# A change to a kernel

A Trainium2 kernel in raw Bass. Each change is traced through the code before it is run; then its result is given, and at the end why.

## The inputs

From the reference program:

~~~python
D_MODEL = 2048
BATCH = 1
SEQ = 256
DEPTH = 1
DEC_BATCH = 8
DEC_SEQ = 8
PAST_LEN = 2048
PAGE_SIZE = 128
HEAD_DIM = 64
ATTN_WIDTH = D_MODEL // 2
N_HEADS_A = ATTN_WIDTH // HEAD_DIM
N_KV_HEADS = 4
GQA = N_HEADS_A // N_KV_HEADS
KV_WIDTH = N_KV_HEADS * HEAD_DIM
CMP_BLOCK = 32
CMP_STRIDE = 16
SEL_BLOCK = 64
SEL_TOPK = 16
WINDOW = 512
SEL_Q_BLOCK = 32
WIN_Q_BLOCK = 128
NUM_BUCKETS = 32
MAX_DISTANCE = 128
SSM_WIDTH = D_MODEL // 4
SSM_GROUP = 16
SSM_GROUPS = SSM_WIDTH // SSM_GROUP
SSM_STATE = 64
GMLP_WIDTH = D_MODEL // 4
GMLP_GROUPS = 4
GMLP_GROUP_DIM = GMLP_WIDTH // GMLP_GROUPS
CHUNK = 128
MIX_WIDTH = ATTN_WIDTH + SSM_WIDTH + GMLP_WIDTH
IN_SPLITS = (ATTN_WIDTH, 6 * KV_WIDTH, 3 * N_HEADS_A, SSM_WIDTH, GMLP_WIDTH, GMLP_WIDTH)
IN_WIDTH = ATTN_WIDTH + 6 * KV_WIDTH + 3 * N_HEADS_A + SSM_WIDTH + 2 * GMLP_WIDTH
MOE_GROUPS = 4
EXPERTS_PER_GROUP = 4
N_EXPERTS = MOE_GROUPS * EXPERTS_PER_GROUP
INNER_TOP_K = 2
D_EXPERT = D_MODEL // 4
EPS = 1e-6
~~~

The reference program's inputs, by name, type and shape:

~~~text
x_prompt: float32 [1, 256, 2048]
x_sample: float32 [8, 8, 2048]
cache_kv_cmp: float32 [160, 1, 128, 4, 2, 64]
cache_kv_sel: float32 [160, 1, 128, 4, 2, 64]
cache_kv_win: float32 [8, 1, 512, 4, 2, 64]
state_ssm_re: float32 [8, 1, 32, 64]
state_ssm_im: float32 [8, 1, 32, 64]
page_table: int32 [8, 16]
rel_bias: float32 [32, 16]
norm_mix: float32 [1, 2048]
w_in: float32 [1, 2048, 4144]
qk_norm: float32 [1, 4, 64]
cmp_pos: float32 [1, 2, 32, 64]
cmp_w1: float32 [1, 2, 2048, 64]
cmp_w2: float32 [1, 2, 64, 64]
ssm_a_re: float32 [1, 32, 64]
ssm_a_im: float32 [1, 32, 64]
ssm_log_dt: float32 [1, 32]
ssm_b_re: float32 [1, 32, 64, 16]
ssm_b_im: float32 [1, 32, 64, 16]
ssm_c_re: float32 [1, 32, 16, 64]
ssm_c_im: float32 [1, 32, 16, 64]
ssm_d: float32 [1, 512]
ssm_glu_w: float32 [1, 512, 512]
ssm_glu_b: float32 [1, 512]
gmlp_norm: float32 [1, 512]
gmlp_ws: float32 [1, 4, 128, 128]
gmlp_bs: float32 [1, 4, 128]
out_norm: float32 [1, 2048]
w_out: float32 [1, 2048, 2048]
norm_ffn: float32 [1, 2048]
router_group_w: float32 [1, 2048, 4]
router_group_b: float32 [1, 4]
router_expert_w: float32 [1, 4, 2048, 4]
router_expert_b: float32 [1, 4, 4]
expert_w1: float32 [1, 16, 2048, 512]
expert_w3: float32 [1, 16, 2048, 512]
expert_w2: float32 [1, 16, 512, 2048]
~~~

## The kernel

This version passes the check below. Parts that the changes do not touch are left out, as marked.

~~~python
from contextlib import ExitStack
import numpy as np
import concourse.bass as bass
from concourse import mybir
F32 = mybir.dt.float32
F32R = mybir.dt.float32r
I32 = mybir.dt.int32
ALU = mybir.AluOpType
ACT = mybir.ActivationFunctionType
AX_X = mybir.AxisListType.X
P = 128
D = 2048
KT = D // P
SEQ, NB, NS = 256, 8, 8
NTS = NB * NS
# ... lines 16 to 21 left out
HD, NQ, NKV, G = 64, 16, 4, 4
AW, KVW = 1024, 256
WIN = 512
SELB, TOPK = 64, 16
NBLK = (PAST + NS + SELB - 1) // SELB
NC_S = (PAST - 32) // 16 + 1
NC_P = (SEQ - 32) // 16 + 1
# ... lines 29 to 43 left out
def constants():
# ... lines 45 to 47 left out
    c["ident"] = np.eye(P, dtype=f)
    c["by_pair"] = (p[:, None] == (p[None, :] % 16) * 8 + p[None, :] // 16).astype(f)
    dist = D0 - np.arange(LB)
    one = (bucket(dist)[None, :] == np.arange(32)[:, None]).astype(f)
# ... lines 52 to 79 left out
    at, off = {}, 0
    for k, a in c.items():
        pack[:a.shape[0], off:off + a.shape[1]] = a
        at[k] = (off, a.shape[0], a.shape[1])
# ... lines 84 to 93 left out
def view(ap, *dims):
    return bass.AP(ap.tensor, ap.offset, [list(ap.ap[0])] + [list(d) for d in dims])
# ... lines 96 to 100 left out
    def mark(self, ins):
        self.n += 1
        ins.then_inc(self.sem, 1)
        return self.n
    def wait(self, n=None):
        self.eng.wait_ge(self.sem, self.base + (self.n if n is None else n))
    def link(self, ins):
        self.mark(ins)
        self.wait()
# ... lines 110 to 118 left out
def split_turned_act(act, jobs, tmp, sems, high_T):
    turned, stored, high, low = sems
    for n, (t, k0) in enumerate(jobs):
# ... lines 122 to 125 left out
def split_turned_dve(dve, jobs, bank, tmp, gain, sems, high_T, low_T):
    turned, stored, high, low = sems
    def rest(n):
        t, k0 = jobs[n]
        x = slice(t * P, t * P + ROWS[t])
        dve.wait_ge(high, n + 1)
        split_low(dve, low_part(low_T, high_T, t, slice(k0, k0 + 4)), tmp[n % 2][:, :, :ROWS[t]], high_T[:, k0:k0 + 4, x]).then_inc(low, 1)
    for n, (t, k0) in enumerate(jobs):
# ... lines 134 to 141 left out
def phase_norm_in(nc, m, io):
    with ExitStack() as ctx:
# ... lines 144 to 150 left out
        tps = ctx.enter_context(nc.psum_tensor("norm_tps", [P, 4, 512], F32))
# ... lines 152 to 157 left out
        brow = ctx.enter_context(nc.sbuf_tensor("bias_row", [NQ, LB], F32))
# ... lines 159 to 162 left out
        C = m.const
        @block.sync
        def _(sp):
# ... lines 166 to 171 left out
            for name, rows in FEAT:
                o, _ = FEAT_AT[name]
                src = io[name]
                sp.dma_start(frow[o:o + rows, :], dram(src, 0, (P, rows), (1, P))).then_inc(feat_in, 16)
# ... lines 176 to 183 left out
        def _(dve):
# ... lines 185 to 189 left out
            dve.tensor_copy(brow[:, :512], tps[:NQ, 3, :]).then_inc(brow_ready, 1)
            dve.tensor_copy(brow[:, 512:], tps[:NQ, 0, P:P + LB - 512]).then_inc(brow_ready, 1)
            for t in range(3):
                r = ROWS[t]
                dve.wait_ge(rms_ready, t + 1)
                dve.reciprocal(rstd[:r, t:t + 1], rms[:r, t:t + 1]).then_inc(rstd_ready, 1)
# ... lines 196 to 201 left out
        def _(act):
            act.wait_ge(eps_set, 2)
            for t in range(3):
# ... lines 205 to 208 left out
                act.activation(junk[:r, :], x[:r, t, :], ACT.Square, accum_out=ssq[:r, t:t + 1]).then_inc(ssq_done, 1)
                act.wait_ge(ssq_done, t + 1)
                act.activation(rms[:r, t:t + 1], ssq[:r, t:t + 1], ACT.Sqrt, bias=m.eps[:r, :], scale=1.0 / D).then_inc(rms_ready, 1)
            split_turned_act(act, jobs, tmp, sems, m.hTh)
        @block.tensor
        def _(pe):
            pe.wait_ge(const_in, 16)
            pe.wait_ge(feat_in, 16 * len(FEAT))
            pe.transpose(tps[:, 0, :NFEAT], frow[:], C("ident")[:NFEAT, :NFEAT]).then_inc(feat_turned, 1)
# ... lines 218 to 220 left out
            pe.matmul(tps[:NQ, 3, :], m.tab[:], C("bias_onehot")[:, :512], start=True, stop=True)
            pe.matmul(tps[:NQ, 0, P:P + LB - 512], m.tab[:], C("bias_onehot")[:, 512:], start=True, stop=True).then_inc(bias_done, 1)
            for n in range(12):
# ... lines 224 to 228 left out
                for j in range(4):
                    k = 4 * q + j
                    mm = pe.transpose(tps[:, n % 2 + 1, j * P:j * P + r], h[:r, t, k * P:(k + 1) * P],
                                      C("ident")[:r, :r])
# ... lines 233 to 250 left out
def stream_pe(pe, z, acc, free_v, free_a):
    with pe.Fori(0, z.pairs) as i:
        for c in range(2):
            pe.wait_ge(free_v, i * 2 + (c + 1))
            pe.wait_ge(free_a, i * 2 + (c + 1))
            for q in range(4):
                pe.wait_ge(z.low, i * 8 + (4 * c + q + 1))
                for kk in range(4):
                    k = 4 * q + kk
                    for t in range(2):
                        x = slice(t * P, t * P + P)
# ... lines 262 to 303 left out
def phase_project(nc, m, io):
    with ExitStack() as ctx:
# ... lines 306 to 313 left out
        def _(sp):
            sp.dma_start(io["bias_rep"], dram(io["bias_rows"], D0 - 2 * P + 1, (0, P), (LB, NQ), (1, TRI))).then_inc(m.rep_out, 16)
# ... lines 316 to 350 left out
def compress_weights(sp, m, io):
# ... lines 352 to 357 left out
    for hh in range(2):
        sp.dma_start(m.qkcol[hh * HD:hh * HD + HD, :], dram(io["qk_norm"], 0, (1, HD), (HD, 4))).then_inc(m.cmp_w_in, 16)
NH = NQ + 2 * NKV
HEADS_IN = (3, 4, 5)
PROMPT = NB
class Sequence:
    def __init__(self, s, m):
        self.tiles = 8 if s < NB else 1
# ... lines 366 to 378 left out
        else:
            self.kc, self.vc = m.kc_p[:], m.vc_p[:]
def phase_compress(nc, m, io):
    kv_flat = NKV * 2 * HD
    with ExitStack() as ctx:
        sb = lambda n, sh: ctx.enter_context(nc.sbuf_tensor(n, sh, F32))
        psm = lambda n, sh: ctx.enter_context(nc.psum_tensor(n, sh, F32))
# ... lines 386 to 390 left out
        tps, zps, kps, vps = psm("cmp_tps", [P, 4, 512]), psm("cmp_zps", [P, 2, 512]), psm("cmp_kps", [P, 512]), psm("cmp_vps", [P, 512])
        n_ = lambda n: m.sem("cmp_" + n)
# ... lines 393 to 400 left out
        late_rows = (slice(HD, P), slice(0, HD))
        rows = (slice(0, HD), slice(HD, P))
# ... lines 403 to 424 left out
        def _(pe):
# ... lines 426 to 429 left out
            def turn(q, kv):
                for g in range(q.tiles):
                    out = bank(q.first[kv] + g)
                    for c in range(4):
                        h, j = divmod(4 * g + c, q.tiles)
                        pair = q.pages[:, j, (h * 2 + kv) * P:(h * 2 + kv + 1) * P]
                        mm = pe.transpose(out[:, c * P:(c + 1) * P], pair, m.const("by_pair"))
                    mm.then_inc(turned, 1)
            def turn_heads(q, t):
                r = ROWS[t]
                pe.wait_ge(pairs_ready, t + 1)
                for g in range(4):
                    out = bank(q.heads + g)
                    for c in range(3):
                        mm = pe.transpose(out[:, c * P:c * P + r], view(hw[:r, 2 * (3 * g + c), :], (1, P)), m.const("ident")[:r, :r])
# ... lines 445 to 456 left out
            def second_layer(s, q):
# ... lines 458 to 464 left out
                for hh in range(2):
                    mm = pe.matmul(view(kps[hh * HD:hh * HD + HD, :], (n, 2), (1, n)), m.w2[:HD, :],
                                   view(gel[:HD, hh * n:], (2 * n, 2), (1, n)), start=True, stop=True)
                mm.then_inc(made, 1)
            def key_sums(s, q):
                pe.wait_ge(squared, s + 1)
                pe.matmul(kps[:, :2 * q.blocks], m.const("half_ones"), ksq[:, :2 * q.blocks], start=True, stop=True).then_inc(sum_made, 1)
# ... lines 472 to 480 left out
            for s, q in enumerate(seqs):
# ... lines 482 to 504 left out
        def store_heads(eng, copy, q, t, me, sem):
            for g in range(4):
                n = q.heads + g
                if n % 2 == me:
                    eng.wait_ge(turned, n + 1)
                    copy(m.qkT[:, 3 * g:3 * g + 3, t * P:t * P + ROWS[t]], view(tps[:, n % 4, :], (P, 3), (1, ROWS[t]))).then_inc(sem, 1)
        @block.vector
        def _(dve):
            gain = m.qkcol[:, 1:2]
            v = Chain(dve, head_step)
            def add_halves(s, q, kv):
# ... lines 516 to 519 left out
                r = rows[kv]
# ... lines 521 to 528 left out
            def norm_keys(s, q):
                n = 2 * q.blocks
                dve.wait_ge(rooted, s + 1)
                dve.reciprocal(kinv[:, :n], kinv[:, :n]).then_inc(k_step, 1)
                dve.wait_ge(k_step, 2 * s + 1)
                dve.scalar_tensor_tensor(out=q.kc, in0=q.kc, scalar=gain, in1=kinv[:, :n], op0=ALU.mult, op1=ALU.mult).then_inc(k_step, 1)
            def head_squares(t):
# ... lines 536 to 539 left out
                v.link(dve.tensor_tensor(view(hw[:r, NQ, :], (NKV * HD, 2), (HD, NKV), (1, HD)), k, k, ALU.mult))
                dve.tensor_reduce(ssq[:r, t, :], hw[:r], AX_X, ALU.add).then_inc(head_sum, 1)
                dve.wait_ge(head_sum, t + 1)
            def head_pairs(t):
                r = ROWS[t]
                q = view(m.proj[:r, t, O_Q:], (HD, NQ), (1, HD))
# ... lines 546 to 548 left out
                v.link(dve.reciprocal(rstd[:r, t, :], rms[:r, t, :]))
                v.mark(dve.tensor_tensor(q, q, view(rstd[:r, t, :], (1, NQ), (0, HD)), ALU.mult))
                v.link(dve.tensor_tensor(k, k, view(rstd[:r, t, NQ:], (NKV, 2), (1, NKV), (0, HD)), ALU.mult))
                if t:
                    dve.wait_ge(turned, seqs[HEADS_IN[t - 1]].heads + 4)
                for p in range(2):
                    v.mark(dve.tensor_tensor(view(hw[:r, 8 * p, :], (HD, 2), (2 * HD, G), (1, HD)),
                                             view(m.proj[:r, t, O_Q + p * 512:], (G * HD, 2), (HD, G), (1, HD)),
                                             view(m.qkg[:r, 0, :], (0, 2), (0, G), (1, HD)), ALU.mult))
                v.link(dve.tensor_tensor(view(hw[:r, NQ, :], (KVW, 2), (HD, NKV), (1, HD)), k, gain_k, ALU.mult))
# ... lines 559 to 562 left out
            for s, q in enumerate(seqs):
# ... lines 564 to 584 left out
        def _(act):
            def move_half(s, q, kv):
# ... lines 587 to 589 left out
                act.copy(late[rows[kv], :NKV * q.hb], zps[late_rows[kv], kv, :NKV * q.hb]).then_inc(moved, 1)
            def gelus(s, q):
# ... lines 592 to 594 left out
                act.activation(gel[:, :NKV * q.blocks], pre[:, :NKV * q.blocks], ACT.Gelu_apprx_tanh, bias=posb[:]).then_inc(gelu, 1)
# ... lines 596 to 598 left out
            def root(s, q):
# ... lines 600 to 603 left out
                act.activation(kinv[:, :n], kps[:, :n], ACT.Sqrt, bias=m.eps[:], scale=1.0 / HD).then_inc(rooted, 1)
            def head_root(t):
                r = ROWS[t]
                act.wait_ge(head_sum, t + 1)
                act.activation(rms[:r, t, :], ssq[:r, t, :], ACT.Sqrt, bias=m.eps[:r, :], scale=1.0 / HD).then_inc(head_rooted, 1)
            act.wait_ge(pos_ready, 1)
            for s, q in enumerate(seqs):
# ... lines 611 to 633 left out
def load_sample_rows(eng, m, io, half, b, kv, wrows, wsem, rows, sem, turned=None, free=None):
    src = io["cache_kv_win"][bass.ds(b, 1)].rearrange("b l (t p) h k d -> k t p (b l h) d", p=P)[kv]
    if free is not None:
        eng.wait_ge(turned, free - 6)
    for t in range(half, 4, 2):
        eng.dma_start(view(wrows[:, t, :], (HD, NKV), (1, HD)), src[t]).then_inc(wsem[half], 16)
    for j in range(half, NPG, 2):
        if free is not None and j // 2 % 2 == 0 and j > 1:
            eng.wait_ge(turned, free - 6 + j // 4 * 2)
        r = eng.value_load(m.ptab[0:1, bass.ds(b * NPG + j, 1)], min_val=0, max_val=N_PHYS - 1)
        page = io["cache_kv_sel"][bass.ds(r, 1)].rearrange("n l p h k d -> k p (n l h) d")
        eng.dma_start(view(rows[:, j, :], (HD, NKV), (1, HD)), page[kv]).then_inc(sem[half], 16)
def phase_prompt_attention(nc, m, io):
    steps = [(t, h) for t in range(2) for h in range(NKV)]
# ... lines 648 to 657 stand in the diff
        S = ctx.enter_context(nc.psum_tensor("pa_S", [P, 4, 512], F32))
        X = ctx.enter_context(nc.psum_tensor("pa_X", [P, 512], F32))
        tps = ctx.enter_context(nc.psum_tensor("pa_tps", [P, 2, 512], F32))
        O = ctx.enter_context(nc.psum_tensor("pa_O", [P, 512], F32))
# ... lines 662 to 670 stand in the diff
        turned, stored, pv, o_read, v_step = n_("turned"), n_("stored"), n_("pv"), n_("o_read"), n_("v_step")
        dt_exp, v_arg, sin_made = n_("dt_exp"), n_("state_arg"), n_("state_sin")
        block = ctx.enter_context(nc.Block())
        def groups(t):
            return [(0, 0)] + [(br, kt) for br in (1, 2) for kt in range(t + 1)]
        first = [0]
        for t, h in steps:
            first.append(first[-1] + len(groups(t)))
        @block.sync
        def _(sp):
            sp.wait_ge(m.rep_out, 16)
            sp.dma_start(bias_tri[:], dram(io["bias_rep"], P - 1, (NQ * TRI - 1, P), (TRI, NQ), (1, 2 * P))).then_inc(tri_in, 16)
            sp.dma_start(io["gate_rows"], m.proj[:NTS, 2, O_GATE:O_GATE + 48]).then_inc(gate_out, 16)
            for i in range(NS):
                to = slice(i, P, NS)
                sp.dma_start(m.bias_win[to, :], dram(io["bias_rows"], NS - 1 - i, (LB, NQ), (1, WIN))).then_inc(bias_in, 16)
                sp.dma_start(near[to, :], dram(io["bias_rows"], D0 - i, (LB, NQ), (1, NS))).then_inc(bias_in, 16)
                sp.dma_start(m.bias_cmp[to, NC_S - 7:], dram(io["bias_rows"], D0 - 97 - i, (LB, NQ), (16, 7))).then_inc(bias_in, 16)
            sp.wait_ge(gate_out, 16)
            for i in range(NS):
                for br in range(3):
                    sp.dma_start(m.gate_s[i:P:NS, br, :],
                                 dram(io["gate_rows"], i * 48 + br * NQ, (1, NQ), (48 * NS, NB))).then_inc(gate_in, 16)
            load_late_inputs(sp, m, io)
            for t in range(3):
                r = ROWS[t]
                if t < 2:
                    for out, br in ((io["p_kv_sel"], 1), (io["p_kv_win"], 2)):
                        o = O_KV + br * kv_flat
                        m.store(sp, dram(out, t * P * kv_flat, (kv_flat, P), (1, kv_flat)), m.proj[:, t, o:o + kv_flat])
                else:
                    o = O_KV + kv_flat
                    m.store(sp, dram(io["s_kv_sel"], 0, (kv_flat, NTS), (1, kv_flat)), m.proj[:NTS, 2, o:o + kv_flat])
                    for b in range(NB):
                        m.store(sp, dram(io["s_kv_win"], (b * WIN + WIN - NS) * kv_flat, (kv_flat, NS), (1, kv_flat)),
                                m.proj[b * NS:b * NS + NS, 2, o + kv_flat:o + 2 * kv_flat])
            m.store(sp, dram(io["s_kv_win"], 0, (WIN * kv_flat, NB), (1, (WIN - NS) * kv_flat)),
                    dram(io["cache_kv_win"], NS * kv_flat, (WIN * kv_flat, NB), (1, (WIN - NS) * kv_flat)))
            k_in, v_in, wk_in, wv_in = m.row_in
            load_sample_rows(sp, m, io, 0, 0, 0, m.wkrows, wk_in, m.krows, k_in)
# ... lines 711 to 739 stand in the diff
                    if n >= 2:
# ... lines 741 to 747 stand in the diff
                pe.wait_ge(stored, first[i + 1])
                if i:
                    pe.wait_ge(o_read, i)
                else:
                    pe.wait_ge(cmp_read, len(steps))
                for g in range(G):
                    pe.matmul(X[:, 256 + g * HD:256 + (g + 1) * HD], pTc[:nc_, g * P:(g + 1) * P],
                              m.vc_p[:nc_, h * HD:(h + 1) * HD], start=True, stop=True)
                    for br in (1, 2):
                        for kt in range(t + 1):
                            v = O_KV + br * kv_flat + h * 2 * HD + HD
                            mm = pe.matmul(O[:, (br - 1) * 256 + g * HD:(br - 1) * 256 + (g + 1) * HD],
                                           pT[:, (br - 1) * 2 + kt, g * P:(g + 1) * P], m.proj[:, kt, v:v + HD],
                                           start=(kt == 0), stop=(kt == t))
                mm.then_inc(pv, 1)
# ... lines 763 to 774 stand in the diff
                for i, (t, h) in enumerate(steps):
                    nc_ = NC_P if t else 7
                    dve.scalar_tensor_tensor(out=lc[i][:, :, :nc_], in0=view(X[:, i * 64:], (16, G), (1, nc_)), scalar=SCALE,
# ... lines 778 to 807 stand in the diff
                dve.wait_ge(pv, i + 1)
                o = m.proj[:, t, O_Q + h * G * HD:O_Q + (h + 1) * G * HD]
                v.mark(dve.tensor_tensor(view(osw[:, 0, :], (HD, 2 * G), (1, HD)), view(O[:], (HD, 2 * G), (1, HD)), view(fac[:, 4:], (1, 2 * G), (0, HD)), ALU.mult))
                v.link(dve.tensor_tensor(view(oc[:], (HD, G), (1, HD)), view(X[:, 256:], (HD, G), (1, HD)), view(fac[:], (1, G), (0, HD)), ALU.mult))
                v.link(dve.tensor_tensor(oc[:], oc[:], osw[:, 0, :], ALU.add))
                dve.tensor_tensor(o, oc[:], osw[:, 1, :], ALU.add).then_inc(o_read, 1)
                dve.wait_ge(o_read, i + 1)
                if i == 4:
                    state_arguments(dve, v, m, A, dt_exp, v_arg)
                elif i == 5:
                    state_inputs(dve, v, m, A, bt, dt_exp, sin_made)
                elif i == 6:
                    state_powers(dve, v, m, A, t1)
            dve.wait_ge(bias_in, 16 * 3 * NS)
            dve.tensor_copy(m.bias_cmp[:, :NC_S - 7], view(m.bias_win[:, 100:101], (0, NC_S - 7)))
            dve.tensor_tensor(view(m.bias_new[:, 0, :], (NS, NB * NB), (1, NS)), view(m.const("own_seq"), (NS, NB * NB), (1, NS)),
# ... lines 824 to 830 stand in the diff
        def _(act):
# ... lines 832 to 844 stand in the diff
                nc_ = NC_P if t else 7
                for j, (br, kt) in enumerate(groups(t)):
                    n = first[i] + j
                    act.wait_ge(turned, n + 1)
                    if i:
                        act.wait_ge(pv, i)
                    if br:
                        act.copy(pT[:, (br - 1) * 2 + kt, :], tps[:, n % 2, :]).then_inc(stored, 1)
                    else:
                        act.copy(pTc[:nc_, :], tps[:nc_, n % 2, :]).then_inc(stored, 1)
                if i + 1 < len(steps):
                    exps(i + 1)
                if i == 4:
# ... lines 858 to 862 left out
class Turned:
    def __init__(self, order, turned0, v0, a0):
        self.at, self.order = {}, order
        self.v0, self.a0 = v0, a0
        done = {"v": v0, "a": a0}
        for i, (name, eng) in enumerate(order):
# ... lines 869 to 884 left out
SA_FIRST = tuple((n, "va"[i % 2]) for i, (n, _) in enumerate(SA_NEXT)) + SA_CMP
# ... lines 886 to 892 left out
def phase_sample_attention(nc, m, io):
    kv_flat = NKV * 2 * HD
    NK = PAST + NTS
    with ExitStack() as ctx:
        sb = lambda n, sh: ctx.enter_context(nc.sbuf_tensor(n, sh, F32))
# ... lines 898 to 901 left out
        Ls, Lw, Lc = sb("sel_logits", [P, NK]), sb("win_logits", [P, WIN + NTS]), sb("cmp_logits", [P, NC_S])
        mx, nmx, den, rden, fac = sb("sa_max", [P, 3]), sb("sa_neg_max", [P, 3]), sb("sa_den", [P, 3]), sb("sa_rden", [P, 3]), sb("sa_fac", [P, 3])
# ... lines 904 to 907 left out
        psm = lambda n, sh: ctx.enter_context(nc.psum_tensor(n, sh, F32))
        tps, S, X, O = psm("sa_tps", [P, 2, 512]), psm("sa_S", [P, 4, 512]), psm("sa_X", [P, 512]), psm("sa_O", [P, 512])
        n_ = lambda n: m.sem("sa_" + n)
# ... lines 911 to 943 left out
        def _(pe):
            I = m.const("ident")
            def turn(g, name, tiles):
                g.wait_bank(pe, stored, name)
                for c, (src, w) in enumerate(tiles):
# ... lines 949 to 961 left out
            def first_logits(b, g):
                pe.wait_ge(q_ready, b + 1)
                for p in range(2):
                    pe.matmul(X[p * 64:p * 64 + 64, 256:256 + NTS], qb[:, p, :], m.qkT[:, 10 + p, 2 * P:], start=True, stop=True)
                for p in range(2):
                    mm = pe.matmul(X[p * 64:p * 64 + 64, :NC_S], qb[:, p, :], kcb[:, p * NC_S:(p + 1) * NC_S], start=True, stop=True)
# ... lines 968 to 970 left out
                for p in range(2):
                    mm = pe.matmul(S[p * 64:p * 64 + 64, 0, :], qb[:, p, :], wkT[:, p, :], start=True, stop=True)
                mm.then_inc(win_ready, 1)
            def compressed(b):
                pe.matmul(X[:, 128:128 + NBLK], pTc[:], m.const("overlap"), start=True, stop=True).then_inc(u_ready, 1)
                pe.wait_ge(early_read, b + 1)
                pe.matmul(S[:, 1, :KVW], pTc[:], m.vc_s[:, bass.ds(b * KVW, KVW)], start=True, stop=True).then_inc(oc_ready, 1)
                pe.wait_ge(u_stored, b + 1)
                pe.matmul(X[:, 192:192 + NBLK], m.const("sum_group"), U[:], start=True, stop=True).then_inc(score_ready, 1)
            def step(b, more, before):
                g = sa_step(b, more)
                before(b)
                for c in (0, 2, 3, 1):
                    if c == 1:
                        pe.wait_ge(oc_read, b + 1)
                    for p in range(2):
                        mm = pe.matmul(S[p * 64:p * 64 + 64, c, :], qb[:, p, :], kT[:, p, c * 512:(c + 1) * 512], start=True, stop=True)
                    mm.then_inc(sel_ready, 1)
                pe.wait_ge(score_read, b + 1)
                for p in range(2):
                    mm = pe.matmul(X[p * 64:p * 64 + 64, 320:320 + NTS], qb[:, p, :], m.qkT[:, 8 + p, 2 * P:], start=True, stop=True)
# ... lines 992 to 996 left out
                rows_v = lambda rows, t: lambda h: rows[:, t, h * HD:(h + 1) * HD]
                new_v = lambda br: lambda h: m.proj[:NTS, 2, O_KV + br * kv_flat + (2 * h + 1) * HD:][:, :HD]
# ... lines 999 to 1012 left out
                for n, (lo, hi) in enumerate(((0, 4), (4, 8), (8, 12), (12, 15), (15, 17))):
                    turn(g, f"p{n}", [(Ls[:, t * P:t * P + w], w) for t, w in ((t, P if t < NPG else NTS) for t in range(lo, hi))])
                arrived(b, v_in, NPG // 2)
                for t in range(NPG):
                    if t % 4 == 0 or t == 15:
                        g.wait_stored(pe, stored, f"p{(t + 1) // 4}")
                    if more and t == 12:
                        pe.wait_ge(pc_ready, b + 2)
                        turn(g, "c", [(Lc[:], NC_S)])
# ... lines 1022 to 1035 left out
            turn(g, "c", [(Lc[:], NC_S)])
# ... lines 1037 to 1069 left out
        def _(dve):
            def set_q(b):
                for hh in range(2):
                    r0 = hh * HD
                    dve.tensor_copy(view(qb[r0:r0 + HD, 0, hh * 32:], (64, 2), (NS, G), (1, NS)),
                                         view(m.qkT[r0:r0 + HD, 0, bass.ds(b * NS + 2 * P, NS)], (G * T, 2), (T, G), (1, NS)))
                dve.tensor_copy(kcb[:], m.kc_s[:, bass.ds(b * (2 * NC_S), 2 * NC_S)]).then_inc(q_ready, 1)
            def first_softmaxes(b, v):
                dve.wait_ge(x_ready, b + 1)
                v.mark(dve.scalar_tensor_tensor(out=Lc[:], in0=X[:, :NC_S], scalar=SCALE, in1=m.bias_cmp[:], op0=ALU.mult, op1=ALU.add))
                dve.wait_ge(x_ready, b + 1)
                v.link(dve.scalar_tensor_tensor(out=Lw[:, WIN:], in0=X[:, 256:256 + NTS], scalar=SCALE,
                                                in1=m.bias_new[:, bass.ds(b, 1), :].rearrange("p a b -> p (a b)"), op0=ALU.mult, op1=ALU.add))
                v.link(dve.tensor_reduce(mx[:, 0:1], Lc[:], AX_X, ALU.max))
                dve.tensor_scalar(nmx[:, 0:1], mx[:, 0:1], -1.0, None, ALU.mult).then_inc(neg_c, 1)
                dve.wait_ge(win_ready, b + 1)
                dve.scalar_tensor_tensor(out=Lw[:, :WIN], in0=S[:, 0, :], scalar=SCALE, in1=m.bias_win[:], op0=ALU.mult, op1=ALU.add).then_inc(early_read, 1)
                dve.wait_ge(early_read, b + 1)
                v.link(dve.tensor_reduce(mx[:, 1:2], Lw[:], AX_X, ALU.max))
                dve.tensor_scalar(nmx[:, 1:2], mx[:, 1:2], -1.0, None, ALU.mult).then_inc(neg_w, 1)
            def compressed_probs(b, v, g):
                v.mark(dve.tensor_copy(gb[:, 0:1], m.gate_s[:, 0, bass.ds(b, 1)]))
                dve.wait_ge(exp_c, b + 1)
                v.link(dve.reciprocal(rden[:, 0:1], den[:, 0:1]))
                dve.tensor_scalar(Lc[:], Lc[:], rden[:, 0:1], None, ALU.mult).then_inc(pc_ready, 1)
                copy_turned(dve, dve.tensor_copy, g, "c")
            def block_parts(b):
                dve.wait_ge(u_ready, b + 1)
                dve.tensor_copy(U[:], X[:, 128:128 + NBLK]).then_inc(u_stored, 1)
            def compressed_output(b):
                dve.wait_ge(oc_ready, b + 1)
                for h in range(NKV):
                    r = slice(h * 32, h * 32 + 32)
                    cp = dve.tensor_scalar(oc[r, :], S[r, 1, h * HD:(h + 1) * HD], gb[r, 0:1], None, ALU.mult)
                cp.then_inc(oc_read, 1)
            def step(b, more):
# ... lines 1106 to 1109 left out
                v.link(dve.reciprocal(rden[:, 1:2], den[:, 1:2]))
                dve.wait_ge(score_ready, b + 1)
                dve.tensor_tensor(sc[:], X[:, 192:192 + NBLK], m.const("sel_keep"), ALU.mult).then_inc(score_read, 1)
                dve.wait_ge(score_read, b + 1)
                v.link(dve.tensor_tensor(sc[:], sc[:], m.const("sel_force"), ALU.add))
# ... lines 1115 to 1123 left out
                for i, c in enumerate((0, 2, 3, 1)):
                    dve.wait_ge(sel_ready, b * 5 + (i + 1))
                    w = 8 if c < 3 else 6
                    ins = dve.scalar_tensor_tensor(out=view(Ls[:, c * 512:], (SELB, w), (1, SELB)), in0=view(S[:, c, :], (SELB, w), (1, SELB)), scalar=SCALE,
                                                   in1=view(mb[:, c * 8:], (1, w), (0, SELB)), op0=ALU.mult, op1=ALU.add)
                    v.mark(ins)
                v.mark(dve.scalar_tensor_tensor(out=Ls[:, PAST - P:PAST], in0=S[:, 3, 384:], scalar=SCALE, in1=tail[:], op0=ALU.mult, op1=ALU.add))
                dve.wait_ge(sel_ready, b * 5 + 5)
                dve.scalar_tensor_tensor(out=Ls[:, PAST:], in0=X[:, 320:320 + NTS], scalar=SCALE,
# ... lines 1133 to 1135 left out
                v.link(dve.tensor_reduce(mx[:, 2:3], Ls[:], AX_X, ALU.max))
                dve.tensor_scalar(nmx[:, 2:3], mx[:, 2:3], -1.0, None, ALU.mult).then_inc(neg_s, 1)
# ... lines 1138 to 1144 left out
                v.link(dve.reciprocal(rden[:, 2:3], den[:, 2:3]))
                v.mark(dve.tensor_tensor(fac[:, 1:2], rden[:, 1:2], gb[:, 2:3], ALU.mult))
                v.link(dve.tensor_tensor(fac[:, 2:3], rden[:, 2:3], gb[:, 1:2], ALU.mult))
# ... lines 1148 to 1176 left out
        def _(act):
            def first_exps(b):
                act.wait_ge(neg_c, b + 1)
                act.activation(Lc[:], Lc[:], ACT.Exp, bias=nmx[:, 0:1], accum_out=den[:, 0:1]).then_inc(exp_c, 1)
                act.wait_ge(neg_w, b + 1)
                act.activation(Lw[:], Lw[:], ACT.Exp, bias=nmx[:, 1:2], accum_out=den[:, 1:2]).then_inc(exp_w, 1)
# ... lines 1183 to 1185 left out
            def step(b, more):
# ... lines 1187 to 1189 left out
                act.activation(Ls[:], Ls[:], ACT.Exp, bias=nmx[:, 2:3], accum_out=den[:, 2:3]).then_inc(exp_s, 1)
# ... lines 1191 to 1207 left out
    sb = lambda n, sh: scope.enter_context(nc.sbuf_tensor(n, sh, F32, side="right"))
# ... lines 1209 to 1212 left out
    sb = lambda n, sh: scope.enter_context(nc.sbuf_tensor(n, sh, F32, side="right"))
# ... lines 1214 to 1216 left out
def state_exponents(act, m, A, dt_exp, v_arg, sin_made):
    act.wait_ge(m.s5_in, 16 * 9)
    act.activation(m.s5_ldt[:], m.s5_ldt[:], ACT.Exp).then_inc(dt_exp, 1)
    act.wait_ge(v_arg, 1)
    act.activation(A[:, 0, :], A[:, 0, :], ACT.Exp).then_inc(dt_exp, 1)
    act.wait_ge(v_arg, 2)
    act.activation(view(A[:, 3, :], (1, 2 * ST)), view(A[:, 1, :], (1, 2 * ST)), ACT.Sin).then_inc(sin_made, 1)
def state_arguments(dve, v, m, A, dt_exp, v_arg):
# ... lines 1225 to 1233 left out
    v.link(dve.scalar_tensor_tensor(out=A[:, 6, :], in0=A[:, 7, :], scalar=-TWO_PI_HI, in1=A[:, 6, :], op0=ALU.mult, op1=ALU.add))
    v.link(dve.scalar_tensor_tensor(out=A[:, 6, :], in0=A[:, 7, :], scalar=-TWO_PI_LO, in1=A[:, 6, :], op0=ALU.mult, op1=ALU.add))
    v.link(ts(A[:, 2, :], A[:, 6, :], 3.1415925, -3.1415925, ALU.min, ALU.max))
    v.link(dve.scalar_tensor_tensor(out=A[:, 7, :], in0=A[:, 2, :], scalar=-1.0, in1=A[:, 2, :], op0=ALU.mult, op1=ALU.min))
# ... lines 1238 to 1241 left out
    v.link(dve.reciprocal(A[:, 9, :], A[:, 8, :]))
# ... lines 1243 to 1300 left out
def load_late_inputs(sp, m, io):
    for par in range(2):
        sp.dma_start(m.s5_ldt[par * SN:(par + 1) * SN, :], dram(io["ssm_log_dt"], par, (0, SN), (2, ST))).then_inc(m.s5_in, 16)
    for ri, src in enumerate((io["ssm_b_re"], io["ssm_b_im"])):
        sp.dma_start(m.s5_b[:, ri], dram(src, 0, (SC, P), (P * SC, ST), (1, SC))).then_inc(m.s5_in, 16)
    for ri, src in enumerate((io["ssm_c_re"], io["ssm_c_im"])):
        sp.dma_start(m.s5_c[:, ri], dram(src, 0, (SN, P), (P * SN, 4), (1, SN))).then_inc(m.s5_in, 16)
    for ri, src in enumerate((io["state_ssm_re"], io["state_ssm_im"])):
# ... lines 1309 to 1312 left out
def phase_s5(nc, m, io):
    with ExitStack() as ctx:
        sb = lambda n, sh: ctx.enter_context(nc.sbuf_tensor(n, sh, F32))
# ... lines 1316 to 1328 left out
        tps = ctx.enter_context(nc.psum_tensor("s5_tps", [P, 4, 512], F32))
        yps = ctx.enter_context(nc.psum_tensor("s5_yps", [P, 4, 512], F32))
        n_ = lambda n: m.sem("s5_" + n)
# ... lines 1332 to 1340 left out
        def _(sp):
            sp.wait_ge(m.o_out, 16 * NB + 16)
            for b in range(NB):
                sp.dma_start(view(m.proj[b * NS:b * NS + NS, 2, O_Q:], (HD, NQ), (1, HD)),
                             dram(io["o_rows"], b * P * HD, (HD, NS), (NS * HD, NQ), (1, HD))).then_inc(m.o_back, 16)
# ... lines 1346 to 1352 left out
        def _(pe):
            pe.wait_ge(in_done, N_IN)
            I = m.const("ident")
# ... lines 1356 to 1372 left out
            for j in range(2 * ST):
# ... lines 1374 to 1376 left out
                r = slice(i % 4 * 32, i % 4 * 32 + 32)
# ... lines 1378 to 1411 left out
            pe.matmul(tps[:, 3, :T], m.const("ones"), y[:, 0, :], start=True, stop=True).then_inc(sum_made, 1)
        @block.scalar
        def _(act):
# ... lines 1415 to 1425 left out
            for mo in range(4):
                act.wait_ge(z_made, mo + 1)
                act.activation(sg[:, mo, :], yps[:, mo, :T], ACT.Sigmoid, bias=m.feat[:, gb + mo:gb + mo + 1]).then_inc(sig, 1)
            act.wait_ge(sum_made, 1)
            act.activation(sg[:, 0, :], tps[:, 3, :T], ACT.Sqrt, bias=m.eps[:], scale=1.0 / 512).then_inc(rms, 1)
# ... lines 1431 to 1446 left out
        def carried_parts(dve, q):
# ... lines 1448 to 1450 left out
            for x, (p, c) in enumerate(((0, 0), (1, 1), (0, 2), (1, 0))):
# ... lines 1452 to 1454 left out
        def _(pool):
            c = Chain(pool, pool_step)
            pool.wait_ge(in_done, N_IN)
            for ri in range(2):
                for par in range(2):
                    last = pool.tensor_scalar(cx[:, ri, :, par, :], craw[:, ri], m.const("even_group")[:, par:par + 1], (1.0, -1.0)[ri], ALU.mult, ALU.mult)
# ... lines 1461 to 1552 left out
def phase_gmlp(nc, m, io):
    with ExitStack() as ctx:
        sb = lambda n, sh: ctx.enter_context(nc.sbuf_tensor(n, sh, F32))
# ... lines 1556 to 1559 left out
        tps = ctx.enter_context(nc.psum_tensor("gm_tps", [P, 512], F32))
        sps = ctx.enter_context(nc.psum_tensor("gm_sps", [NTS, 64], F32))
        mps = ctx.enter_context(nc.psum_tensor("gm_mix", [P, 3, 512], F32))
        n_ = lambda n: m.sem("gm_" + n)
# ... lines 1564 to 1573 left out
        def _(act):
# ... lines 1575 to 1577 left out
            for t in range(3):
                r = ROWS[t]
                act.wait_ge(summed, t + 1)
                act.activation(rms[:r, t, :], ssq[:r, t, :], ACT.Sqrt, bias=m.eps[:r, :], scale=1.0 / P).then_inc(rooted, 1)
        @block.tensor
        def _(pe):
# ... lines 1584 to 1589 left out
            pe.matmul(sps[:, 32:36], m.const("spread8"), m.feat[:NS, bs:bs + 4], start=True, stop=True).then_inc(spread, 1)
# ... lines 1591 to 1598 left out
        def _(dve):
            v = Chain(dve, v_step)
            dve.wait_ge(turned, 1)
            dve.tensor_tensor(wT[:], view(tps[:], (P, 4), (1, P)), view(m.const("causal_T"), (0, 4), (1, P)), ALU.mult).then_inc(wT_ready, 1)
            dve.wait_ge(spread, 1)
            v.link(dve.tensor_copy(bsS[:], sps[:, 32:36]))
            dve.tensor_tensor(view(wS[:, 0, :], (NTS, 4), (NS, NB), (1, NS)), view(sps[:], (NS, 4), (0, NB), (1, NS)),
                              view(m.const("causal_seq_T"), (0, 4), (NS, NB), (1, NS)), ALU.mult).then_inc(wS_ready, 1)
            for t in range(3):
# ... lines 1608 to 1611 left out
                dve.tensor_reduce(ssq[:r, t, :], view(sq[:r], (P, 4), (1, P)), AX_X, ALU.add).then_inc(summed, 1)
# ... lines 1613 to 1636 left out
def phase_merge(nc, m, io):
    with ExitStack() as ctx:
        sb = lambda n, sh: ctx.enter_context(nc.sbuf_tensor(n, sh, F32))
        junk, ssq, rms, rstd = sb("mg_junk", [P, 1024]), sb("mg_ssq", [P, 6]), sb("mg_rms", [P, 6]), sb("mg_rstd", [P, 6])
        tps = ctx.enter_context(nc.psum_tensor("mg_tps", [P, 2, 512], F32))
        n_ = lambda n: m.sem("mg_" + n)
# ... lines 1643 to 1656 left out
        def _(act):
            for t in range(3):
# ... lines 1659 to 1661 left out
                for c in range(2):
# ... lines 1663 to 1665 left out
                    act.activation(junk[:r, :(AW, 512)[c]], part(t, c), ACT.Square, accum_out=ssq[:r, i:i + 1]).then_inc(summed, 1)
                    act.wait_ge(summed, i + 1)
                    act.activation(rms[:r, i:i + 1], ssq[:r, i:i + 1], ACT.Sqrt, bias=m.eps[:r, :], scale=1.0 / (AW, 512)[c]).then_inc(rooted, 1)
# ... lines 1669 to 1715 left out
        sb = lambda n, sh: ctx.enter_context(nc.sbuf_tensor(n, sh, F32))
        acc = [[ctx.enter_context(nc.psum_tensor(f"out_acc{c}{t}", [P, 512], F32)) for t in range(3)] for c in range(2)]
        n_ = lambda n: m.sem("out_" + n)
# ... lines 1719 to 1773 left out
def phase_route(nc, m, io):
    with ExitStack() as ctx:
        sb = lambda n, sh: ctx.enter_context(nc.sbuf_tensor(n, sh, F32))
# ... lines 1777 to 1779 left out
        lg, le = sb("rt_lg", [P, 3, 4]), sb("rt_le", [P, 12, 4])
# ... lines 1781 to 1788 left out
        tps = ctx.enter_context(nc.psum_tensor("rt_tps", [P, 2, 512], F32))
# ... lines 1790 to 1792 left out
        n_ = lambda n: m.sem("rt_" + n)
        turned, stored, logits, oh_ready, counted = n_("turned"), n_("stored"), n_("logits"), n_("oh_ready"), n_("counted")
# ... lines 1795 to 1805 left out
        def _(pe):
# ... lines 1807 to 1825 left out
            for t in range(3):
                r = ROWS[t]
                pe.matmul(lps[:r, t, :20], part[:, t * P:t * P + r], fold[:, :20], start=True, stop=True).then_inc(logits, 1)
# ... lines 1829 to 1836 left out
        def _(act):
# ... lines 1838 to 1842 left out
            act.activation(rms[:], tot[:], ACT.Sqrt, bias=m.eps[:], scale=1.0 / D).then_inc(rooted, 1)
# ... lines 1844 to 1851 left out
            act.activation(ex[:], ex[:], ACT.Exp).then_inc(exps, 1)
# ... lines 1853 to 1864 left out
        def _(dve):
# ... lines 1866 to 1870 left out
            for n, (t, k0) in enumerate(jobs):
# ... lines 1872 to 1874 left out
                if n == 5:
                    dve.wait_ge(summed, 1)
                    red(tot[:], m.ffn_ssq[:], AX_X, ALU.add).then_inc(totalled, 1)
                if n == 7:
                    dve.wait_ge(rooted, 1)
                    dve.reciprocal(rstd[:], rms[:]).then_inc(scale_ready, 1)
# ... lines 1881 to 1883 left out
            dve.wait_ge(logits, 3)
# ... lines 1885 to 1900 left out
            ts(oh[:, 2, :], oh[:, 2, :], m.const("low_half")[:, 0:1], None, ALU.mult).then_inc(oh_ready, 1)
# ... lines 1902 to 1962 left out
def phase_moe(nc, m, io):
    with ExitStack() as ctx:
        sb = lambda n, sh: ctx.enter_context(nc.sbuf_tensor(n, sh, F32))
# ... lines 1966 to 1972 left out
        X = m.proj[:, 0, D:2 * D]
# ... lines 1974 to 1976 left out
        n_ = lambda n: m.sem("ex_" + n)
# ... lines 1978 to 2226 left out
def memory(nc, ctx):
    m = Memory()
    m.pack, at = constants()
    m.sem = nc.alloc_semaphore
    sb = lambda name, shape: ctx.enter_context(nc.sbuf_tensor(name, shape, F32))
    m.cpack = sb("cpack", list(m.pack.shape))
    def const(name):
        off, rows, cols = at[name]
        return m.cpack[:rows, off:off + cols]
    m.const = const
# ... lines 2237 to 2276 left out
    sb = lambda n: scope.enter_context(nc.sbuf_tensor(n, [P, 4, 512], F32, side="right"))
    m.ring, m.high, m.low = ([sb(f"{n}{i}") for i in range(RING)] for n in ("w_raw", "w_high", "w_low"))
def decoder_step(nc, io):
    with ExitStack() as ctx:
        ctx.enter_context(nc.allow_non_contiguous_dma(reason="small tables, and diagonals of the bias row"))
        m = memory(nc, ctx)
        def sb(scope, name, shape):
            return scope.enter_context(nc.sbuf_tensor(name, shape, F32))
# ... lines 2285 to 2297 left out
        with ExitStack() as s:
# ... lines 2299 to 2301 left out
            m.qkT = sb(s, "qkT", [P, 12, T])
            with ExitStack() as s2:
                m.kc_p, m.vc_p = sb(s2, "kc_p", [P, 2 * NC_P]), sb(s2, "vc_p", [NC_P, KVW])
# ... lines 2305 to 2309 left out
                rows = ctx.enter_context(ExitStack())
# ... lines 2311 to 2354 left out
~~~

## The check

Each version is built for the chip and then run in the instruction-level simulator with its race detector on. The run must end, and the outputs must be finite and agree with the reference within bounds. A version can fail by a data race, a semaphore race, a deadlock, NaN or inf, wrong values, a read of memory that it has not written, or a refusal by the build. The simulator fills memory that was never written with NaN and refuses most reads of bytes that still belong to an earlier tile.

## Change 1, to the kernel above

~~~diff
--- before.py
+++ after.py
@@ -648,10 +648,10 @@
     kv_flat = NKV * 2 * HD
     with ExitStack() as ctx:
         sb = lambda n, sh: ctx.enter_context(nc.sbuf_tensor(n, sh, F32))
-        lg = [sb(f"pa_logits{u}", [P, 2, G, 2 * P]) for u in range(2)]
+        lg = [sb(f"pa_logits{u}", [P, 2, G, 2 * P]) for u in range(4)]
         lc = [sb(f"pa_logits_cmp{i}", [P, G, 16]) for i in range(len(steps))]
-        mx, nmx = sb("pa_max", [P, 12]), [sb(f"pa_neg_max{u}", [P, 12]) for u in range(2)]
-        den = [sb(f"pa_den{u}", [P, 12]) for u in range(2)]
+        mx, nmx = sb("pa_max", [P, 12]), [sb(f"pa_neg_max{u}", [P, 12]) for u in range(4)]
+        den = [sb(f"pa_den{u}", [P, 12]) for u in range(4)]
         rden, ok, fac = sb("pa_rden", [P, 12]), sb("pa_any_key", [P, 4]), sb("pa_fac", [P, 12])
         pT, pTc = sb("pa_pT", [P, 4, 512]), sb("pa_pTc", [NC_P, 512])
         osw, oc = sb("pa_osw", [P, 2, G * HD]), sb("pa_oc", [P, G * HD])
@@ -662,9 +662,7 @@
         bias_tri = sb("pa_bias", [P, NQ, 2 * P])
         near = sb("bias_new_keys", [P, NS])
         A, bt, t1 = sb("s5_small", [P, 16, ST]), sb("s5_b_part", [P, 2, ST, SC]), sb("s5_power_part", [P, 2, ST, CH // 2])
-        qz = sb("pa_q_padded", [P, NQ, 2 * P])
         n_ = lambda n: m.sem("pa_" + n)
-        q_zeroed, q_padded = n_("q_zeroed"), n_("q_padded")
         tri_in, bias_in, gate_out, gate_in = n_("tri_in"), n_("bias_in"), n_("gate_out"), n_("gate_in")
         logits, logits_read, neg_max, probs = n_("logits"), n_("logits_read"), n_("neg_max"), n_("probs")
         cmp_scores, cmp_read = n_("cmp_scores"), n_("cmp_read")
@@ -711,29 +709,28 @@
             sp.wait_ge(gate_in, 16 * 3 * NS)
         @block.tensor
         def _(pe):
-            def score(i):
-                t, h = steps[i]
-                p = h // 2
-                if i:
-                    pe.wait_ge(logits_read, i)
+            def score(pair, br):
+                t, p = steps[2 * pair][0], steps[2 * pair][1] // 2
+                if pair or br:
+                    pe.wait_ge(logits_read, 2 * pair + br)
                 for g in range(G):
-                    q = qz[:, h * G + g, t * P:t * P + P]
-                    for br in range(2):
-                        mm = pe.matmul(S[:, br * 2 + g // 2, g % 2 * 256:g % 2 * 256 + (t + 1) * P], q,
-                                       m.qkT[:, 8 + br * 2 + p, :(t + 1) * P], start=True, stop=True)
+                    for hh in range(2):
+                        rows = slice(hh * HD, hh * HD + HD)
+                        mm = pe.matmul(S[:, hh * 2 + g // 2, g % 2 * 256:g % 2 * 256 + (t + 1) * P], m.qkT[rows, p * G + g, t * P:t * P + P],
+                                       m.qkT[rows, 8 + br * 2 + p, :(t + 1) * P], start=True, stop=True)
                 mm.then_inc(logits, 1)
-            pe.wait_ge(q_padded, 1)
-            score(0)
+            score(0, 0)
+            score(0, 1)
             for i, (t, h) in enumerate(steps):
-                nc_ = NC_P if t else 7
+                nc_, rows = NC_P if t else 7, slice(h % 2 * HD, h % 2 * HD + HD)
                 for g in range(G):
-                    mm = pe.matmul(X[:, i * 64 + g * 16:i * 64 + g * 16 + nc_], qz[:, h * G + g, t * P:t * P + P],
-                                   m.kc_p[:, h // 2 * NC_P:h // 2 * NC_P + nc_], start=True, stop=True)
+                    mm = pe.matmul(X[:, i * 64 + g * 16:i * 64 + g * 16 + nc_], m.qkT[rows, h // 2 * G + g, t * P:t * P + P],
+                                   m.kc_p[rows, h // 2 * NC_P:h // 2 * NC_P + nc_], start=True, stop=True)
             mm.then_inc(cmp_scores, 1)
             for i, (t, h) in enumerate(steps):
                 nc_ = NC_P if t else 7
-                if i + 1 < len(steps):
-                    score(i + 1)
+                if i + 2 < len(steps):
+                    score(i // 2 + 1, i % 2)
                 pe.wait_ge(probs, i + 1)
                 for j, (br, kt) in enumerate(groups(t)):
                     n = first[i] + j
@@ -741,7 +738,7 @@
                         pe.wait_ge(stored, n - 1)
                     for g in range(G):
                         if br:
-                            mm = pe.transpose(tps[:, n % 2, g * P:(g + 1) * P], lg[i % 2][:, br - 1, g, kt * P:(kt + 1) * P], m.const("ident"))
+                            mm = pe.transpose(tps[:, n % 2, g * P:(g + 1) * P], lg[i % 4][:, br - 1, g, kt * P:(kt + 1) * P], m.const("ident"))
                         else:
                             mm = pe.transpose(tps[:nc_, n % 2, g * P:(g + 1) * P], lc[i][:, g, :nc_], m.const("ident"))
                     mm.then_inc(turned, 1)
@@ -763,12 +760,6 @@
         @block.vector
         def _(dve):
             v = Chain(dve, v_step)
-            dve.wait_ge(q_zeroed, 1)
-            for hh in range(2):
-                rows = slice(hh * HD, hh * HD + HD)
-                for p in range(2):
-                    c = dve.tensor_copy(qz[rows, (2 * p + hh) * G:(2 * p + hh + 1) * G, :], m.qkT[rows, p * G:(p + 1) * G, :2 * P])
-            c.then_inc(q_padded, 1)
             dve.wait_ge(tri_in, 16)
             def cmp_logits():
                 dve.wait_ge(cmp_scores, 1)
@@ -778,30 +769,38 @@
                                              in1=view(bias_tri[:, h * G, (1 - t) * P + 31:], (2 * P, G), (16, nc_)),
                                              op0=ALU.mult, op1=ALU.add).then_inc(cmp_read, 1)
                 dve.wait_ge(cmp_read, len(steps))
-            def logits_and_maxima(i):
-                t, h = steps[i]
-                nk, nc_ = (t + 1) * P, NC_P if t else 7
-                L, Lc = lg[i % 2], lc[i]
-                tri = bias_tri[:, h * G, (1 - t) * P:]
-                dve.wait_ge(logits, i + 1)
-                for br in range(2):
-                    v.mark(dve.scalar_tensor_tensor(out=view(L[:, br, 0, :], (2 * P, G), (1, nk)), in0=view(S[:, br * 2, :], (256, G), (1, nk)),
+            def unit(pair, br):
+                dve.wait_ge(logits, 2 * pair + br + 1)
+                for hh in range(2):
+                    i = 2 * pair + hh
+                    t, h = steps[i]
+                    nk = (t + 1) * P
+                    tri = bias_tri[:, h * G, (1 - t) * P:]
+                    v.mark(dve.scalar_tensor_tensor(out=view(lg[i % 4][:, br, 0, :], (2 * P, G), (1, nk)), in0=view(S[:, hh * 2, :], (256, G), (1, nk)),
                                                     scalar=SCALE, in1=view(tri, (2 * P, G), (1, nk)), op0=ALU.mult, op1=ALU.add))
                 v.wait()
                 dve.sem_inc(logits_read, 1)
-                if i == 0:
-                    cmp_logits()
-                v.mark(dve.tensor_reduce(mx[:, 4:12], view(L[:, 0, 0, :], (2 * P, 2 * G), (1, nk)), AX_X, ALU.max))
-                v.link(dve.tensor_reduce(mx[:, 0:4], Lc[:, :, :nc_], AX_X, ALU.max))
-                dve.tensor_scalar(nmx[i % 2][:], mx[:], -1.0, None, ALU.mult).then_inc(neg_max, 1)
+            def maxima(i):
+                t, h = steps[i]
+                nk, nc_ = (t + 1) * P, NC_P if t else 7
+                v.mark(dve.tensor_reduce(mx[:, 4:12], view(lg[i % 4][:, 0, 0, :], (2 * P, 2 * G), (1, nk)), AX_X, ALU.max))
+                v.link(dve.tensor_reduce(mx[:, 0:4], lc[i][:, :, :nc_], AX_X, ALU.max))
+                dve.tensor_scalar(nmx[i % 4][:], mx[:], -1.0, None, ALU.mult).then_inc(neg_max, 1)
                 dve.wait_ge(neg_max, i + 1)
-            logits_and_maxima(0)
+            unit(0, 0)
+            unit(0, 1)
+            cmp_logits()
+            maxima(0)
+            maxima(1)
             for i, (t, h) in enumerate(steps):
-                if i + 1 < len(steps):
-                    logits_and_maxima(i + 1)
-                v.mark(dve.tensor_scalar(ok[:], nmx[i % 2][:, 0:4], 1e29, None, ALU.is_lt))
+                if i + 2 < len(steps):
+                    unit(i // 2 + 1, i % 2)
+                    if i % 2:
+                        maxima(i + 1)
+                        maxima(i + 2)
+                v.mark(dve.tensor_scalar(ok[:], nmx[i % 4][:, 0:4], 1e29, None, ALU.is_lt))
                 dve.wait_ge(probs, i + 1)
-                v.link(dve.reciprocal(rden[:], den[i % 2][:]))
+                v.link(dve.reciprocal(rden[:], den[i % 4][:]))
                 gates = view(m.proj[:, t, O_GATE + h * G:], (NQ, 3), (1, G))
                 v.link(dve.tensor_tensor(view(fac[:], (G, 3), (1, G)), view(rden[:], (G, 3), (1, G)), gates, ALU.mult))
                 v.link(dve.tensor_tensor(fac[:, 0:4], fac[:, 0:4], ok[:], ALU.mult))
@@ -824,7 +823,6 @@
                               view(near[:], (0, NB * NB), (1, NS)), ALU.add)
         @block.gpsimd
         def _(pool):
-            pool.memset(qz[:], 0.0).then_inc(q_zeroed, 1)
             k_in, v_in, wk_in, wv_in = m.row_in
             load_sample_rows(pool, m, io, 1, 0, 0, m.wkrows, wk_in, m.krows, k_in)
         @block.scalar
@@ -832,13 +830,13 @@
             def exps(i):
                 t, h = steps[i]
                 nk, nc_ = (t + 1) * P, NC_P if t else 7
-                L, Lc = lg[i % 2], lc[i]
+                L, Lc = lg[i % 4], lc[i]
                 act.wait_ge(neg_max, i + 1)
                 for g in range(G):
-                    act.activation(Lc[:, g, :nc_], Lc[:, g, :nc_], ACT.Exp, bias=nmx[i % 2][:, g:g + 1], accum_out=den[i % 2][:, g:g + 1])
+                    act.activation(Lc[:, g, :nc_], Lc[:, g, :nc_], ACT.Exp, bias=nmx[i % 4][:, g:g + 1], accum_out=den[i % 4][:, g:g + 1])
                     for br in range(2):
                         c = 4 + br * G + g
-                        e = act.activation(L[:, br, g, :nk], L[:, br, g, :nk], ACT.Exp, bias=nmx[i % 2][:, c:c + 1], accum_out=den[i % 2][:, c:c + 1])
+                        e = act.activation(L[:, br, g, :nk], L[:, br, g, :nk], ACT.Exp, bias=nmx[i % 4][:, c:c + 1], accum_out=den[i % 4][:, c:c + 1])
                 e.then_inc(probs, 1)
             exps(0)
             for i, (t, h) in enumerate(steps):
~~~

### Trace

1. The hunks, in order.
- Allocation: `lg`, `nmx`, `den` go from 2 to 4 slots.
- `qz` ([P, 16, 256]) and the semaphores `q_zeroed`, `q_padded` are removed.
- PE `score(pair, br)`: 64-row matmuls on `m.qkT[rows, ...]` into `S` bank `hh * 2 + g // 2`. `logits` and `logits_read` now count units `2 * pair + br`. The compressed-score matmuls into `X` take `rows` by `h % 2`.
- PE transposes read `lg[i % 4]`.
- DVE: the padding copies go.
- DVE: `logits_and_maxima` splits into `unit` and `maxima`; indices become `% 4`.
- Pool: the memset of `qz` goes.
- ACT: `exps` uses `% 4`.

2. Space. One `lg` slot is 2·4·256·4 = 8192 bytes per partition, so two more add 16384. `qz` frees 16·256·4 = 16384. `nmx` and `den` add 4·48 = 192 bytes. Net growth is 192 bytes; PSUM stays at 4+1+2+1 = 8 banks.

3. Operands and values. The old copy put `m.qkT[rows, p*G:(p+1)*G, :2*P]` into `qz` slot `(2p+hh)*G`, with zeros in the other 64 partitions. So head h = 2p+hh has its queries at `m.qkT[hh*64:hh*64+64, p*G+g]`. The new code reads exactly that, against the same rows of keys, so each product equals the padded one. Both operands start at partition 0 or both at 64. The Trainium skill, "TensorE: Matmul & The Clock Gate", takes the row tile position from that start partition and allows 0/32/64/96. It also states that matmuls in distinct row groups run concurrently. `m.qkT` is written by `store_heads` in `phase_compress`; the writer of `m.kc_p` includes `norm_keys` through `q.kc`. Both were read in this phase before the change.

4. Removed waits. PE loses `wait_ge(q_padded, 1)`, DVE loses `wait_ge(q_zeroed, 1)`. These ordered the memset, the copies and the reads of `qz`. The DVE copies themselves read `m.qkT` with no wait on its writers, so ordering against the earlier phase never came from these semaphores. The lines joining the phases are left out.

5. Unit counts. `steps` has 8 entries: t = 0 for i = 0..3, t = 1 for i = 4..7; pairs 0..3 give (t, p) = (0,0), (0,1), (1,0), (1,1). PE issues units 0 and 1 first, then trip i = 0..5 issues `score(i//2+1, i%2)`, unit i+2: i=0 → (1,0) = 2, i=3 → (2,1) = 5, i=5 → (3,1) = 7. Unit u waits `logits_read >= u`. DVE unit u waits `logits >= u+1` and increments `logits_read` after `v.wait()`. Both reach 8. `neg_max`: maxima 0, 1, then (2,3) at i=1, (4,5) at i=3, (6,7) at i=5, in ascending order, total 8.

6. Is there a cycle? PE trip i needs DVE unit i+1, which is in the prologue for i=0 and at the top of DVE trip i−1 otherwise. That top follows `pv >= i−1`, from PE trip i−2. DVE trip i waits `logits >= i+3`, issued at the top of PE trip i before `probs`. ACT `exps(2)` at the end of trip 1 needs `neg_max >= 3`, made in DVE trip 1 after unit 3, which needs PE trip 1's top, DVE unit 2 and `pv >= 1`; none needs `exps(2)`. `cmp_read = 8` comes in the DVE prologue. Every wait is reachable.

7. Slot reuse. `unit` in DVE trip i writes `lg` of steps 2·pair and 2·pair+1. Trips 0 and 1 fill slots 2, 3, fresh. Trip 2 writes slots 0, 1, last read by PE transposes of steps 0, 1; DVE trip 1 has passed `dve.wait_ge(pv, i + 1)` = 2, and `pv` follows `stored >= first[2]`, which follows `turned`. Trip 4 writes slots 2, 3 after `pv >= 4`. `nmx[0]`, `nmx[1]` are rewritten in trip 3 after `probs >= 3` of trip 2. `den[0]` is rewritten by `exps(4)` after `neg_max >= 5`, later than trip 0's linked reciprocal. `mx` reuse is closed by `dve.wait_ge(neg_max, i + 1)`. `maxima` reads both branches only on odd trips, after both units and their `v.wait()`.

8. `S` banks. Rows 0–63 write banks 0, 1; rows 64–127 write banks 2, 3. Within one unit no bank sees two row tiles. Across units the same mapping holds, and `logits_read` stands between. The DVE view `S[:, hh*2, :]` with `(256, G)` lands on `g//2*512 + g%2*256`, matching the writes. Each matmul has `start=True, stop=True`, so cleared bits cost nothing.

9. `X` bank. Do two row tiles write one bank unordered? `X` is [P, 512] fp32, 2048 bytes, one bank. Every matmul writes all 128 partitions, since the stationary slice has P columns.
- i=0: h=0, rows 0:64, columns 0..54.
- i=1: h=1, rows 64:128, columns 64..118.
- i=2: rows 0:64, columns 128..182.
- i=7: h=3, rows 64:128, columns 448 + 48 + 15 = 511 at most.
The loop holds no wait, and the only increment is `mm.then_inc(cmp_scores, 1)` after the last trip. So the g=3 matmul of step 0 (row tile 0) is followed directly by the g=0 matmul of step 1 (row tile 64), same bank, same four quadrants, seven such changes in all. The Trainium skill, "PSUM — Partial Sum Buffer", states that different row tiles may not access one bank at the same time, that software must synchronise them, and that such a pair raises the collision error from four fp32 columns upward, whereas different column tiles may share a bank. Here `nc_` is 7 or 15. Disjoint columns do not help, as the rule goes by bank and quadrant. Program order of start and finish does not prevent overlap, by step 3. The padded `qz` kept all these matmuls on the full 128 rows, one tile; the change removes that. No printed line closes this conflict.

10. Remaining neighbours. The last `score(0, 1)` matmul writes `S` bank 3 from rows 64:128 and the next writes `X`, a different bank. The later 15- or 7-row matmul into `X[:, 256 + g*HD:]` follows `pe.wait_ge(cmp_read, len(steps))`. Transposes into `tps` follow `probs`, and touch other banks than `S`.

11. Weighing. Counts, slot reuse, values and space close in steps 2 to 8. The one open fault is step 9: unsynchronised TensorE writes from alternating row tiles into the single bank of `X`. It arises in the PE prologue, at the change from step 0 to step 1, and the missing ordering holds on every schedule. Forecast: the run is stopped by the race detector for a PSUM bank conflict; a refusal at build is the lesser alternative.

Verdict before the run: it fails with a data race (chance of passing: 12 in 100).

### Result

The version failed with a data race.

~~~text
PsumBankConflict: PSUM bank conflict (core 0): PE WRITE(pa_X) and the earlier PE WRITE(pa_X) both use PSUM bank 4, partitions 0-31, and nothing orders them: the earlier instruction is PE instruction #2658 and engine PE is only synchronized with PE instructions through #2646. PSUM collision: two Tensor Engine matmuls from different row tiles (stationary operands at SBUF partitions 0 and 64, tiling mode 64x128) write the same PSUM bank quadrant (partitions 0-127 and 0-127) without ordering. The PE array runs different row tiles of one tiling mode concurrently; on trn2 this is NRT error 1004 (PSUM_COLLISION) at 4 or more fp32 columns per matmul and silently wrong sums at 1-2 columns.
Prior Instruction I-5260 :  PE Matmult out=[dt.float32@pa_X_set+48:[[512, 128], [1, 7]]] in=[dt.float32@kc_p_set:[[30, 64], [1, 7]], dt.float32@qkT_set+960:[[3840, 64], [1, 128]]] start_tensor_calc=True stop_tensor_calc=True tile_size=(64, 128) tile_position=(0, 0) 
Current Instruction I-5261 :  PE Matmult out=[dt.float32@pa_X_set+64:[[512, 128], [1, 7]]] in=[dt.float32@kc_p_set+1920:[[30, 64], [1, 7]], dt.float32@qkT_set+245760:[[3840, 64], [1, 128]]] start_tensor_calc=True stop_tensor_calc=True tile_size=(64, 128) tile_position=(64, 0) 
~~~

## Trying a fix

Step 9 found it: I-5260 (`kc_p_set`, partition 0, step 0's g=3, `pa_X` offset 48) and I-5261 (partition 64, step 1's g=0, offset 64) share bank 4. Grouping by `h % 2` leaves one row-tile change; a counted wait must order it.

~~~diff
--- before.py
+++ after.py
@@ -722,10 +722,14 @@
             score(0, 0)
             score(0, 1)
-            for i, (t, h) in enumerate(steps):
-                nc_, rows = NC_P if t else 7, slice(h % 2 * HD, h % 2 * HD + HD)
-                for g in range(G):
-                    mm = pe.matmul(X[:, i * 64 + g * 16:i * 64 + g * 16 + nc_], m.qkT[rows, h // 2 * G + g, t * P:t * P + P],
-                                   m.kc_p[rows, h // 2 * NC_P:h // 2 * NC_P + nc_], start=True, stop=True)
-            mm.then_inc(cmp_scores, 1)
+            for hh in range(2):
+                rows = slice(hh * HD, hh * HD + HD)
+                for i in range(hh, len(steps), 2):
+                    t, h = steps[i]
+                    nc_ = NC_P if t else 7
+                    for g in range(G):
+                        mm = pe.matmul(X[:, i * 64 + g * 16:i * 64 + g * 16 + nc_], m.qkT[rows, h // 2 * G + g, t * P:t * P + P],
+                                       m.kc_p[rows, h // 2 * NC_P:h // 2 * NC_P + nc_], start=True, stop=True)
+                mm.then_inc(cmp_scores, 1)
+                pe.wait_ge(cmp_scores, hh + 1)
             for i, (t, h) in enumerate(steps):
                 nc_ = NC_P if t else 7
@@ -763,5 +767,5 @@
             dve.wait_ge(tri_in, 16)
             def cmp_logits():
-                dve.wait_ge(cmp_scores, 1)
+                dve.wait_ge(cmp_scores, 2)
                 for i, (t, h) in enumerate(steps):
                     nc_ = NC_P if t else 7
~~~

Steps 0, 2, 4, 6 use row tile 0 and finish before `wait_ge(cmp_scores, 1)` lets row tile 64 start, so no unordered pair is left in `X`. The second increment follows that wait, so it cannot race with it, and DVE now waits for 2. Addresses and values stay the same. `S` keeps one row tile per bank. The remaining risk is a fault after the prologue that the stop hid; a pass is likely. Chance of passing: 87 in 100.

The patched version passed the check.

The pass confirms that the conflict on `X` is cured under the simulator; the patched version was not run on a chip. The first wait, after the even steps, supplies the missing order. The second trip's `pe.wait_ge(cmp_scores, hh + 1)` adds more order than needed: PE waits for the odd steps before `score(1, 0)`, though later writes into `X` already follow `cmp_read`. The 64-row matmuls stay.

## Why change 1 failed

The deciding rule comes from the Trainium skill, "PSUM — Partial Sum Buffer": writes to one bank and quadrant from different row tiles of one tiling mode need software synchronisation. Before the change, the zero-padded `qz` kept these matmuls at 128 rows, all one tile. A chip is expected to raise the collision too: the same page reports error 1004 from four fp32 columns, and these write 7 or 15 (not run on a chip).

The trace in hindsight. The forecast was right. Step 9 decided it and holds, with the pair and the seven tile changes named correctly. One statement needs correction. Step 7's last sentence is too narrow: `maxima(0)` and `maxima(1)` run in the prologue, also after both units and their `v.wait()`. Step 9's 511 for i=7 holds as a bound; the last column written is 510. The result settles that the build accepts the kernel, so the refusal that step 11 left open did not occur. The trace named no second fault; the patched version keeps the counts, slots and `S` banks of steps 5 to 8, and its pass supports them for the simulator only. Steps 3 and 4 rested on left-out lines: the writers of `m.kc_p` and the ordering between phases. Step 7 used `Chain` counts whose constructor is left out.

To carry over. When matmuls that used all 128 rows come to use different row tiles of one tiling mode, list every PSUM bank and quadrant they write and check that each is written from one row tile, or that an explicit drain of PE, or a wait which follows the completion of the earlier tile's matmuls, directly or through another engine, separates the tiles; disjoint columns do not suffice.
